# Reordering the first adaLN modulation: scale rows and row scaling ahead of the shift projection, with the matching load order and waits

A Trainium2 kernel in raw Bass, reviewed for correctness before it was run.

## The reference

~~~python
import jax, jax.numpy as jnp
from jax import lax
import numpy as np
D_MODEL = 1024
BATCH = 1
SEQ = 1024
DEPTH = 1
CHUNK = 64
HEAD_DIM = 64
RWKV_WIDTH = D_MODEL // 2
ATT_WIDTH = D_MODEL - RWKV_WIDTH
MIX_WIDTH = RWKV_WIDTH + ATT_WIDTH
RWKV_HEADS = RWKV_WIDTH // HEAD_DIM
ATT_HEADS = ATT_WIDTH // HEAD_DIM
KV_HEADS = 2
GROUP = ATT_HEADS // KV_HEADS
KV_WIDTH = KV_HEADS * HEAD_DIM
WINDOW = 128
WINDOW_CHUNKS = WINDOW // CHUNK
DECAY_LORA = 32
ICLR_LORA = 32
VALUE_LORA = 32
GATE_LORA = 96
D_FF = 2816
CONV_WIDTH = 3
N_ATT_COLS = ATT_WIDTH + 2 * KV_WIDTH
N_RWKV_COLS0 = 3 * RWKV_WIDTH + DECAY_LORA + ICLR_LORA + GATE_LORA
N_RWKV_COLS = N_RWKV_COLS0 + VALUE_LORA
N_IN0 = N_ATT_COLS + N_RWKV_COLS0
N_IN = N_ATT_COLS + N_RWKV_COLS
RMS_EPS = 1e-6
LNX_EPS = 64e-5
NEG_INF = -1e30
kernel_name = "hybrid_rwkv7_swa_sink_convffn_adaln"
def rms_norm(x, gain, eps=RMS_EPS):
    xf = x.astype(jnp.float32)
    y = xf * lax.rsqrt(jnp.mean(xf * xf, axis=-1, keepdims=True) + eps)
    return (y * gain.astype(jnp.float32)).astype(x.dtype)
def modulate(h, shift, scale):
    return h * (1 + scale[:, None, :]) + shift[:, None, :]
def shift_prev(t, n=1):
    pad = [(0, 0)] * t.ndim
    pad[1] = (n, 0)
    return jnp.pad(t, pad)[:, :t.shape[1]]
def rwkv7_scan(r, w, k, v, a, b):
    B, S, H, N = r.shape
    def step(state, inp):
        r_t, w_t, k_t, v_t, a_t, b_t = inp
        sa = jnp.einsum('bhvk,bhk->bhv', state, a_t)
        state = (state * w_t[:, :, None, :] + sa[..., None] * b_t[:, :, None, :]
                 + v_t[..., None] * k_t[:, :, None, :])
        y_t = jnp.einsum('bhvk,bhk->bhv', state, r_t)
        return state, y_t
    tm = lambda t: jnp.moveaxis(t, 1, 0)
    s0 = jnp.zeros((B, H, N, N), jnp.float32)
    _, y = lax.scan(step, s0, (tm(r), tm(w), tm(k), tm(v), tm(a), tm(b)))
    return jnp.moveaxis(y, 0, 1)
def rwkv7_time_mix(p, mu, w0, w_up, a0, a_up, v0, v_up, g_up, k_k, k_a, r_k, lnx_g, lnx_b, v_first):
    B, S, _ = p.shape
    f32 = lambda t: t.astype(jnp.float32)
    heads = lambda t: t.reshape(B, S, RWKV_HEADS, HEAD_DIM)
    p = p + (shift_prev(p) - p) * mu
    W = RWKV_WIDTH
    r, k, v = p[..., :W], p[..., W:2 * W], p[..., 2 * W:3 * W]
    o = 3 * W
    w_lo = p[..., o:o + DECAY_LORA]; o += DECAY_LORA
    a_lo = p[..., o:o + ICLR_LORA]; o += ICLR_LORA
    g_lo = p[..., o:o + GATE_LORA]; o += GATE_LORA
    w_log = -jax.nn.softplus(-(w0 + jnp.tanh(w_lo) @ w_up)) - 0.5
    decay = jnp.exp(-jnp.exp(f32(w_log)))
    if v0 is None:
        v_first = v
    else:
        v_lo = p[..., o:o + VALUE_LORA]
        v = v + (v_first - v) * jax.nn.sigmoid(v0 + v_lo @ v_up)
    a = jax.nn.sigmoid(a0 + a_lo @ a_up)
    g = jax.nn.sigmoid(g_lo) @ g_up
    kk = heads(f32(k * k_k))
    kk = kk / jnp.maximum(jnp.linalg.norm(kk, axis=-1, keepdims=True), 1e-12)
    k = k * (1 + (a - 1) * k_a)
    rh, kh, vh, ah = heads(f32(r)), heads(f32(k)), heads(f32(v)), heads(f32(a))
    y = rwkv7_scan(rh, heads(decay), kh, vh, -kk, kk * ah)
    mean = jnp.mean(y, axis=-1, keepdims=True)
    var = jnp.mean(jnp.square(y - mean), axis=-1, keepdims=True)
    y = ((y - mean) * lax.rsqrt(var + LNX_EPS)).reshape(B, S, W) * f32(lnx_g) + f32(lnx_b)
    bonus = jnp.sum(rh * kh * f32(r_k), axis=-1, keepdims=True) * vh
    y = y + bonus.reshape(B, S, W)
    return (y * f32(g)).astype(p.dtype), v_first
def window_blocks(t):
    parts = [shift_prev(t, j) for j in range(WINDOW_CHUNKS - 1, 0, -1)] + [t]
    return jnp.concatenate(parts, axis=2)
def swa_sink_attention(q, k, v, q_gain, k_gain, sinks):
    B, S, _ = q.shape
    nC = S // CHUNK
    q = rms_norm(q.reshape(B, S, ATT_HEADS, HEAD_DIM), q_gain)
    k = rms_norm(k.reshape(B, S, KV_HEADS, HEAD_DIM), k_gain)
    qc = q.reshape(B, nC, CHUNK, KV_HEADS, GROUP, HEAD_DIM)
    kw = window_blocks(k.reshape(B, nC, CHUNK, KV_HEADS, HEAD_DIM))
    vw = window_blocks(v.reshape(B, nC, CHUNK, KV_HEADS, HEAD_DIM))
    s = jnp.einsum('bcqhgd,bckhd->bhgcqk', qc, kw,
                   preferred_element_type=jnp.float32) * (HEAD_DIM ** -0.5)
    chunk_idx = jnp.arange(nC)[:, None]
    key_blk = jnp.arange(WINDOW_CHUNKS * CHUNK)[None, :] // CHUNK
    valid = chunk_idx >= (WINDOW_CHUNKS - 1 - key_blk)
    s = jnp.where(valid[:, None, :], s, NEG_INF)
    sink = sinks.astype(jnp.float32).reshape(KV_HEADS, GROUP)[None, :, :, None, None, None]
    m = jnp.maximum(jnp.max(s, axis=-1, keepdims=True), sink)
    pe = jnp.exp(s - m)
    denom = jnp.sum(pe, axis=-1, keepdims=True) + jnp.exp(sink - m)
    probs = (pe / denom).astype(v.dtype)
    o = jnp.einsum('bhgcqk,bckhd->bcqhgd', probs, vw)
    return o.reshape(B, S, ATT_WIDTH)
def conv_ffn(h, w_up, conv_w, conv_b, w_down):
    u = h @ w_up
    acc = u * conv_w[CONV_WIDTH - 1] + conv_b
    for j in range(CONV_WIDTH - 1):
        acc = acc + shift_prev(u, CONV_WIDTH - 1 - j) * conv_w[j]
    gate, up = acc[..., :D_FF], acc[..., D_FF:]
    return (jax.nn.silu(gate) * up) @ w_down
def setup_inputs(seed: int = 0) -> dict:
    key = jax.random.key(seed)
    ks = iter(jax.random.split(key, 40))
    nrm = lambda shape, scale: jax.random.normal(next(ks), shape, jnp.float32) * scale
    uni = lambda shape, lo, hi: jax.random.uniform(next(ks), shape, jnp.float32, lo, hi)
    L, L1 = DEPTH, DEPTH - 1
    return {
        "x": nrm((BATCH, SEQ, D_MODEL), 1.0),
        "c": nrm((BATCH, D_MODEL), 1.0),
        "ada_w": nrm((L, D_MODEL, 6 * D_MODEL), D_MODEL ** -0.5),
        "ada_b": nrm((L, 6 * D_MODEL), 0.02),
        "norm_mix_g": 1.0 + nrm((L, D_MODEL), 0.02),
        "norm_ffn_g": 1.0 + nrm((L, D_MODEL), 0.02),
        "w_in0": nrm((D_MODEL, N_IN0), D_MODEL ** -0.5),
        "w_in": nrm((L1, D_MODEL, N_IN), D_MODEL ** -0.5),
        "shift_mu0": uni((N_RWKV_COLS0,), 0.0, 1.0),
        "shift_mu": uni((L1, N_RWKV_COLS), 0.0, 1.0),
        "rwkv_w0": uni((L, RWKV_WIDTH), -6.0, -1.0),
        "rwkv_w_up": nrm((L, DECAY_LORA, RWKV_WIDTH), DECAY_LORA ** -0.5),
        "rwkv_a0": nrm((L, RWKV_WIDTH), 0.1),
        "rwkv_a_up": nrm((L, ICLR_LORA, RWKV_WIDTH), ICLR_LORA ** -0.5),
        "rwkv_v0": nrm((L1, RWKV_WIDTH), 0.1),
        "rwkv_v_up": nrm((L1, VALUE_LORA, RWKV_WIDTH), VALUE_LORA ** -0.5),
        "rwkv_g_up": nrm((L, GATE_LORA, RWKV_WIDTH), GATE_LORA ** -0.5),
        "rwkv_k_k": 0.85 + nrm((L, RWKV_WIDTH), 0.05),
        "rwkv_k_a": 1.0 + nrm((L, RWKV_WIDTH), 0.05),
        "rwkv_r_k": nrm((L, RWKV_HEADS, HEAD_DIM), 0.1),
        "rwkv_lnx_g": 1.0 + nrm((L, RWKV_WIDTH), 0.02),
        "rwkv_lnx_b": nrm((L, RWKV_WIDTH), 0.02),
        "attn_q_gain": 1.0 + nrm((L, HEAD_DIM), 0.02),
        "attn_k_gain": 1.0 + nrm((L, HEAD_DIM), 0.02),
        "attn_sinks": nrm((L, ATT_HEADS), 1.0),
        "w_out": nrm((L, MIX_WIDTH, D_MODEL), MIX_WIDTH ** -0.5),
        "ffn_w_up": nrm((L, D_MODEL, 2 * D_FF), D_MODEL ** -0.5),
        "ffn_conv_w": nrm((L, CONV_WIDTH, 2 * D_FF), CONV_WIDTH ** -0.5),
        "ffn_conv_b": nrm((L, 2 * D_FF), 0.02),
        "ffn_w_down": nrm((L, D_FF, D_MODEL), D_FF ** -0.5),
    }
def reference(x, c, ada_w, ada_b, norm_mix_g, norm_ffn_g, w_in0, w_in, shift_mu0, shift_mu,
              rwkv_w0, rwkv_w_up, rwkv_a0, rwkv_a_up, rwkv_v0, rwkv_v_up, rwkv_g_up, rwkv_k_k,
              rwkv_k_a, rwkv_r_k, rwkv_lnx_g, rwkv_lnx_b, attn_q_gain, attn_k_gain, attn_sinks,
              w_out, ffn_w_up, ffn_conv_w, ffn_conv_b, ffn_w_down):
    cond = jax.nn.silu(c)
    v_first = None
    for l in range(DEPTH):
        first = l == 0
        mod = cond @ ada_w[l] + ada_b[l]
        sh1, sc1, g1, sh2, sc2, g2 = jnp.split(mod, 6, axis=-1)
        h = modulate(rms_norm(x, norm_mix_g[l]), sh1, sc1)
        proj = h @ (w_in0 if first else w_in[l - 1])
        q = proj[..., :ATT_WIDTH]
        k = proj[..., ATT_WIDTH:ATT_WIDTH + KV_WIDTH]
        v = proj[..., ATT_WIDTH + KV_WIDTH:N_ATT_COLS]
        attn_out = swa_sink_attention(q, k, v, attn_q_gain[l], attn_k_gain[l], attn_sinks[l])
        rwkv_out, v_first = rwkv7_time_mix(
            proj[..., N_ATT_COLS:], shift_mu0 if first else shift_mu[l - 1],
            rwkv_w0[l], rwkv_w_up[l], rwkv_a0[l], rwkv_a_up[l],
            None if first else rwkv_v0[l - 1], None if first else rwkv_v_up[l - 1],
            rwkv_g_up[l], rwkv_k_k[l], rwkv_k_a[l], rwkv_r_k[l], rwkv_lnx_g[l], rwkv_lnx_b[l], v_first)
        mix = jnp.concatenate([rwkv_out, attn_out], axis=-1) @ w_out[l]
        x = x + g1[:, None, :] * mix
        h = modulate(rms_norm(x, norm_ffn_g[l]), sh2, sc2)
        x = x + g2[:, None, :] * conv_ffn(h, ffn_w_up[l], ffn_conv_w[l], ffn_conv_b[l], ffn_w_down[l])
    return x
_drawn_inputs = setup_inputs
def setup_inputs(seed=0):
    import zlib
    import numpy as np
    out = dict(_drawn_inputs(seed))
    spreads = {}
    factors = {'norm_mix_g': 6.203,
     'norm_ffn_g': 26.699,
     'rwkv_a0': 6.382,
     'rwkv_lnx_g': 200.0,
     'rwkv_lnx_b': 200.0,
     'attn_q_gain': 40.494,
     'attn_k_gain': 35.539,
     'attn_sinks': 8.0,
     'ffn_conv_b': 32.845,
     'rwkv_w_up': 7.912,
     'rwkv_k_k': 33.483}
    for name, (base, spread) in spreads.items():
        noise = np.random.default_rng([zlib.crc32(name.encode()), seed]).standard_normal(out[name].shape)
        drawn = base * np.exp(spread * noise) if base else spread * noise
        out[name] = __import__('jax').numpy.asarray(drawn.astype(out[name].dtype))
    for name, factor in factors.items():
        out[name] = (out[name] * factor).astype(out[name].dtype)
    return out
~~~

## The kernel before

This version passed the check below.

Parts that the change does not touch are left out, as marked.

~~~python
import math
from contextlib import ExitStack
import numpy as np
import concourse.bass as bass
from concourse import mybir
F32 = mybir.dt.float32
F32R = mybir.dt.float32r
ALU = mybir.AluOpType
ACT = mybir.ActivationFunctionType
AX_X = mybir.AxisListType.X
P = 128
D = 1024
S = 1024
KT = D // P
HALF = 512
CH = 64
HD = 64
RW = 512
NJ = RW // P
FF = 2816
NF = FF // P
NIN = 20
NADA = 48
NATT = 6
RMS_EPS = 1e-6
LNX_EPS = 64e-5
DEC = math.exp(-0.5)
NEG = -1e30
DL, IL, GL = 32, 32, 96
NCP = HALF // P
NLEV = 5
NQ = 2 * NCP
V_MU, V_ADAB, V_GMIX, V_GFFN = 0, 20, 68, 76
V_GAIN, V_EPS, V_LEPS, V_SINK = 84, 89, 90, 91
V_TINY, V_CONV = 95, 96
V_N = V_CONV + NF * 2 * 4
J_W0, J_A0, J_KK, J_KA, J_RK, J_G, J_B, J_N = 0, 1, 2, 3, 4, 5, 6, 8
C_ID, C_BLK, C_ONE, C_M4, C_OFF1, C_OFF1T, C_LEV, C_RST = 0, 1, 2, 3, 7, 8, 9, 14
C_N = C_RST + 4
AHEAD = {
# ... lines 41 to 45 left out
def constants():
# ... lines 47 to 56 left out
    reset = np.tile((np.arange(HALF) % CH != 0)[None, :], (P, 1))
    return np.concatenate([m.astype(np.float32) for m in mats] + [reset.astype(np.float32)], axis=1)
def build(nc, xT, condc, condb, adaw0, adaw, vecs, consts, win, loraw, jvecs, wout, wup, wdown, outT):
    with ExitStack() as ctx:
        sems = {}
        def sem(name):
            if name not in sems:
                sems[name] = ctx.enter_context(nc.semaphore(name))
# ... lines 65 to 69 left out
        projD = nc.dram_tensor("projD", (NIN - NATT, P, S), F32, kind="Internal").ap()
        mixD = nc.dram_tensor("mixD", (KT, P, S), F32, kind="Internal").ap()
        x1D = nc.dram_tensor("x1D", (KT, P, S), F32, kind="Internal").ap()
        A0 = -(-nc.sbuf_base // 32) * 32 / 1024.0
        ctx.enter_context(nc.sbuf_tensor("arena", [P, 206 * 256], F32))
        vec = at("vec", A0 + 0, [P, V_N])
        jv = at("jv", A0 + 2.5, [P, NJ * J_N])
        omu = at("omu", A0 + 1.5, [P, NIN])
        mod = at("mod", A0 + 1.75, [P, NADA])
        modA = at("modA", A0 + 2, [P, 2 * KT])
        omka = at("omka", A0 + 2.25, [P, 1])
        ccol = at("ccol", A0 + 2.375, [P, KT])
        sbias = at("sbias", A0 + 2.4375, [P, KT])
        con = at("con", A0 + 3, [P, C_N * P])
        wraw = at("wraw", A0 + 13, [P, 2, 1024])
        whi = at("whi", A0 + 21, [P, 2, 1024], F32R)
        wlo = at("wlo", A0 + 29, [P, 2, 1024], F32R)
        B = A0 + 37
        HI = at("HI", B, [P, KT, S], F32R)
        LO = at("LO", B + 32, [P, KT, S], F32R)
        X = at("X", B + 64, [P, KT, S])
# ... lines 91 to 93 left out
        sqt = at("sqt", B + 120, [P, 2, S])
        rstd = at("rstd", B + 128, [P, S])
        sqa = at("sqa", B + 132, [P, S])
        adas = at("adas", B + 136, [P, KT, D])
        srow = at("srow", B + 116, [1, D])
        pr = at("pr", B + 136, [P, 2, S])
        mst = at("mst", B + 64, [P, 2, S])
# ... lines 101 to 105 left out
        DW = NF // 2 * P
# ... lines 107 to 143 left out
        assert o[0] <= A0 + 206, o[0]
        o[0] = B + 64
        aqkv = alloc("aqkv", [P, NATT, CH + S])
        asq = alloc("asq", [P, 2, HALF])
        assert o[0] <= B + 96
        o[0] = B + 144
        asd = alloc("asd", [P, 2, HALF])
        stg = alloc("stg", [P, 2, 512])
        sb_s = alloc("sb_s", [P, 2, 4, P])
        pe_ = alloc("pe_", [P, 2, 4, P])
        pt = alloc("pt", [P, 2, 4, P])
        vn = alloc("vn", [P, 2, P])
        sm = alloc("sm", [P, 2, 5, 4])
        negc = alloc("negc", [P, P])
        assert o[0] <= B + 168.5
        ps = ctx.enter_context(nc.psum_tensor("ps", [P, 8, HALF], F32))
        def cm(n, k=1):
            return con[:, n * P:(n + k) * P]
        ident, blk, ones = cm(C_ID), cm(C_BLK), cm(C_ONE)
        def two(b):
            return ps[:, b:b + 2, :].rearrange("p a b -> p (a b)")
        T_OUT, T_UP = NIN, NIN + KT
        block = ctx.enter_context(nc.Block())
        @block.sync
        def _(sp):
            for name, n in AHEAD.items():
                for full in ((name + "0", name + "1") if name.endswith("_out") and name != "y_out" else (name,)):
                    sp.sem_inc(sem(full), n)
            sp.dma_start(vec[:, :], vecs).then_inc(sem("vec_in"), 16)
            sp.dma_start(ccol[:, :], condc).then_inc(sem("ccol_in"), 16)
            for t in range(KT):
                sp.dma_start(X[:, t, :], xT[t]).then_inc(sem(f"x_in{t}"), 16)
                if t == 5:
                    sp.dma_start(cond[:, :], condb).then_inc(sem("cond_in"), 16)
                if t == 3:
                    sp.dma_start(con[:, 0:3 * P], consts[:, 0:3 * P]).then_inc(sem("sums_in"), 16)
            for k in range(0, KT, 4):
                sp.dma_start(adas[:, k:k + 4, :], adaw0[k:k + 4].rearrange("a p d -> p a d")).then_inc(sem(f"adas_in{k // 4}"), 16)
            for t in range(KT):
                if t >= 4:
                    wait(sp, "ada_used", t - 3)
                sp.dma_start(adat[:, t % 4, :], adaw[t]).then_inc(sem(f"ada_in{t % 4}"), 16)
                if t == 1:
                    for p in range(2):
                        sp.dma_start(wraw[:, p, :], win[p]).then_inc(sem(f"w_in{p}"), 16)
            sp.dma_start(con[:, 3 * P:], consts[:, 3 * P:]).then_inc(sem("con_in"), 16)
            def load_ada(n, s):
                wait(sp, "ada_used", n - 3)
                sp.dma_start(adat[:, s, :], adaw[n]).then_inc(sem(f"ada_in{s}"), 16)
            def load_w(src, tile, p, n):
                wait(sp, "wlo_made", n)
                sp.dma_start(wraw[:, p, :], src[tile]).then_inc(sem(f"w_in{p}"), 16)
            def in_proj(i, ada=False, store=False, last=False):
                for p in range(2):
                    if ada:
                        for s in range(4):
                            load_ada(8 + i * 8 + 4 * p + s, s)
                    if not last:
                        load_w(win, i * 2 + 2 + p, p, i * 2 + 1 + p)
                    else:
                        load_w(wout, p, p, i * 2 + 1 + p)
                    if store:
                        wait(sp, "evac", i * 2 + 1 + p)
                        sp.dma_start(projD[i * 2 + p - NATT], pr[:, p, :]).then_inc(sem(f"proj_out{p}"), 16)
            with sp.Fori(0, 3) as i:
                in_proj(i, ada=True)
            in_proj(3, ada=True, store=True)
            with sp.Fori(4, 9) as i:
                in_proj(i, store=True)
            in_proj(9, store=True, last=True)
            for p in range(2):
                wait(sp, f"proj_out{p}", 16 * (NIN - NATT) // 2)
            wait(sp, "tile_mm", NIN)
            sp.dma_start(lwa[:, :], projD[0]).then_inc(sem("lora_in"), 16)
            sp.dma_start(lg[:, :], projD[1]).then_inc(sem("lora_in"), 16)
            sp.dma_start(jv[:, :], jvecs).then_inc(sem("jv_in"), 16)
            def load_half(j, hf):
                sp.dma_start(rkv[hf][:, :, :], projD[bass.ds(j * 3 + 2, 3), :, hf * HALF:(hf + 1) * HALF].rearrange("a p s -> p a s")).then_inc(sem(f"rkv_in{hf}"), 16)
                sp.dma_start(lw[hf][:, :, :], loraw[j]).then_inc(sem(f"rkv_in{hf}"), 16)
            def store_y(j, hf):
                wait(sp, "y_ready", j * 2 + hf + 1)
# ... lines 225 to 254 left out
            def out_proj(i, last):
# ... lines 256 to 258 left out
                for p in range(2):
                    if not last:
                        load_w(wout, i * 2 + 2 + p, p, i * 2 + 1 + p + T_OUT)
                    else:
                        load_w(wup, p, p, i * 2 + 1 + p + T_OUT)
                    wait(sp, "x1_made", i * 2 + p + 1)
                    sp.dma_start(x1D[i * 2 + p], X[:, bass.ds(i * 2 + p, 1), :].rearrange("p a s -> p (a s)") ).then_inc(sem("x1_store"), 16)
            with sp.Fori(0, KT // 2 - 1) as i:
                out_proj(i, False)
            out_proj(KT // 2 - 1, True)
            def load_down(d, hf):
                sp.dma_start(draw[hf][:, :], wdown[d, :, hf * DW:(hf + 1) * DW]).then_inc(sem(f"wd_in{hf}"), 16)
            wait(sp, "rstd", 2)
            load_down(0, 0)
            wait(sp, "x1_store", 16 * KT)
            sp.dma_start(x1in[:, :], x1D[0]).then_inc(sem("x1_in"), 16)
            with sp.Fori(0, NF - 1) as f:
                for p in range(2):
                    load_w(wup, f * 2 + 2 + p, p, f * 2 + 1 + p + T_UP)
            wait(sp, "act_made", NF)
            load_down(0, 1)
            with sp.Fori(0, KT - 1) as d:
                for hf in range(2):
                    wait(sp, "down_mm", d * 2 + hf + 1)
                    load_down(d + 1, hf)
                wait(sp, "y2_made", d + 1)
                sp.dma_start(outT[d], x1in[:, :]).then_inc(sem("out_out"), 16)
                wait(sp, "out_out", d * 16 + 16)
                sp.dma_start(x1in[:, :], x1D[d + 1]).then_inc(sem("x1_in"), 16)
            wait(sp, "y2_made", KT)
            sp.dma_start(outT[KT - 1], x1in[:, :]).then_inc(sem("out_out"), 16)
            wait(sp, "out_out", 16 * KT)
        @block.scalar
        def _(act):
            def squares():
                for t in range(KT):
                    wait(act, f"x_in{t}", 16)
                    if t >= 2:
                        wait(act, "sq_sum", t - 1)
                    act.activation(sqt[:, t % 2, :], X[:, t, :], ACT.Square).then_inc(sem("sq"), 1)
            def squares1(t):
                wait(act, "x1_made", t + 1)
                wait(act, "sq_sum", KT + t - 1)
                act.activation(sqt[:, t % 2, :], X[:, t, :], ACT.Square).then_inc(sem("sq"), 1)
            def norm(n):
                wait(act, "ssq_mm", n + 1)
                act.activation(rstd[:, :], two(4), ACT.Ln, bias=vec[:, V_EPS:V_EPS + 1], scale=1.0 / D).then_inc(sem("rms_ln"), 1)
                wait(act, "rms_ln", n + 1)
                act.activation(rstd[:, :], rstd[:, :], ACT.Exp, scale=-0.5).then_inc(sem("rstd"), 1)
                if n == 1:
                    wait(act, "tile_mm", T_UP)
                shift = 24 * n
                for t in range(KT):
                    wait(act, "h_scaled", n * KT + t + 1)
                    bias = mod[:, shift + t:shift + t + 1]
                    act.activation(HI[:, t, :], X[:, t, :], ACT.Identity, bias=bias).then_inc(sem("h_hi"), 1)
                    if t % 2:
                        act.activation(X[:, t, :], X[:, t, :], ACT.Identity, bias=bias).then_inc(sem("h_made"), 1)
            def split_hi(p, nth, tiles_before):
                wait(act, f"w_in{p}", nth)
                wait(act, "tile_mm", tiles_before)
                act.activation(whi[:, p, :], wraw[:, p, :], ACT.Copy).then_inc(sem("whi_made"), 1)
            wait(act, "ccol_in", 16)
            act.activation(ccol[:, :], ccol[:, :], ACT.Silu).then_inc(sem("ccol"), 1)
            act.preload_act_table_set("natural_log_exp_and_others")
            wait(act, "vec_in", 16)
            squares()
            wait(act, "cond_in", 16)
            act.activation(cond[:, :], cond[:, :], ACT.Silu).then_inc(sem("cond"), 1)
            act.preload_act_table_set("natural_log_exp_and_others")
            for p in range(2):
                wait(act, f"w_in{p}", 16)
                act.activation(whi[:, p, :], wraw[:, p, :], ACT.Copy).then_inc(sem("whi_made"), 1)
            norm(0)
            def exps(c, e):
                wait(act, "s_nmax", c + 1)
                wait(act, "p_mm", c - 1)
                for g in range(4):
                    act.activation(pe_[:, e, g, :], sb_s[:, e, g, :], ACT.Exp, bias=sm[:, e, 1, g:g + 1],
                                   scale=HD ** -0.5, accum_out=sm[:, e, 3, g:g + 1]).then_inc(sem("p_exp"), 1)
                act.activation(sm[:, e, 4, :], sm[:, e, 2, :], ACT.Exp).then_inc(sem("sink_exp"), 1)
            def pt_evac(c, e):
                wait(act, "p_mm", c + 1)
                wait(act, "o_mm", c - 1)
                act.activation(pt[:, e, :, :].rearrange("p a b -> p (a b)"), ps[:, 6, :], ACT.Copy).then_inc(sem("pt"), 1)
            def head_std(t):
                for hf in range(2):
                    wait(act, "qn_mm", t * 2 + hf + 1)
                    wait(act, "qn", t * 2 + hf - 1)
                    act.activation(asd[:, hf, :], ps[:, 4 + hf, :], ACT.Ln, bias=vec[:, V_EPS:V_EPS + 1], scale=1.0 / HD).then_inc(sem("qln"), 1)
                    wait(act, "qln", t * 2 + hf + 1)
                    act.activation(asd[:, hf, :], asd[:, hf, :], ACT.Exp, scale=-0.5).then_inc(sem("qsd"), 1)
# ... lines 351 to 394 left out
            def sigmoids(it, j):
# ... lines 396 to 399 left out
                act.preload_act_table_set("natural_log_exp_and_others")
            def gate_and_squares(it, first=False):
                wait(act, "kkr", it + 1)
                act.activation(h["ksq"], h["kk"], ACT.Square).then_inc(sem("ksq"), 1)
# ... lines 404 to 412 left out
            def kk_norm(it):
                wait(act, "kss_mm", it + 1)
                act.activation(h["nrm"], ps[:, 7, :], ACT.Ln, bias=vec[:, V_TINY:V_TINY + 1]).then_inc(sem("kln"), 1)
                wait(act, "kln", it + 1)
                act.activation(h["nrm"], h["nrm"], ACT.Exp, scale=-0.5).then_inc(sem("nrm"), 1)
# ... lines 418 to 431 left out
            def y_var(it):
                wait(act, "yvar_mm", it + 1)
                act.activation(h["ysq"], ps[:, 6, :], ACT.Ln, bias=vec[:, V_LEPS:V_LEPS + 1], scale=1.0 / HD).then_inc(sem("yln"), 1)
                wait(act, "yln", it + 1)
                act.activation(h["ysq"], h["ysq"], ACT.Exp, scale=-0.5).then_inc(sem("sd"), 1)
            def step(j, par, first=False, second=False, last=False):
                it = j * 2 + par
                jn = j if par == 0 else j + 1
                for cp in range(NCP):
                    wait(act, "nat_mm", it * NCP + cp + 1)
                    act.activation(nat[par][:, cp, :, :].rearrange("p a b -> p (a b)"), ps[:, cp, :], ACT.Copy).then_inc(sem("nat"), 1)
                if not first and not second:
                    y_var(it - 2)
                if not last:
# ... lines 446 to 509 left out
            def up(f, more):
                for p in range(2):
                    wait(act, "tile_mm", T_UP + f * 2 + p + 1)
                    wait(act, "act_made", f)
                    c = V_CONV + (f * 2 + p) * 4
                    act.activation(gu[:, p, :], two(2 * p + 4 * up.par), ACT.Identity,
                                   bias=vec[:, bass.ds(c + 3, 1)], scale=vec[:, bass.ds(c + 2, 1)]).then_inc(sem("conv0"), 1)
                    if more:
                        split_hi(p, 16 * (NIN // 2 + KT // 2) + f * 16 + 32, T_UP + f * 2 + p + 1)
                if not more:
                    act_hi(2, 3)
                wait(act, "convolved", f * 2 + 1)
                act.activation(gu[:, 0, :], gu[:, 0, :], ACT.Silu).then_inc(sem("silu"), 1)
            down_hi(0, 16)
            with act.Fori(0, NF // 2 - 1) as i:
                for par in range(2):
                    up.par = par
                    up(i * 2 + par, True)
            up.par = 0
            up(NF - 2, True)
            wait(act, "wlo_made", T_UP + 2 * NF)
            act_hi(0, 2)
            up.par = 1
            up(NF - 1, False)
            act_hi(3, NF // 2)
            down_hi(1, 16)
            act_hi(NF // 2, NF)
            with act.Fori(1, KT) as d:
                for hf in range(2):
                    down_hi(hf, d * 16 + 16)
        @block.vector
        def _(dve):
            def lo_row(n, t):
                wait(dve, "h_hi", n * KT + t + 1)
                dve.scalar_tensor_tensor(out=LO[:, t, :], in0=X[:, t, :], scalar=mod[:, 24 * n + t:24 * n + t + 1],
                                         in1=HI[:, t, :].bitcast(F32), op0=ALU.add, op1=ALU.subtract).then_inc(sem("h_lo"), 1)
            def scaled_row(n, t):
                dve.scalar_tensor_tensor(out=X[:, t, :], in0=X[:, t, :], scalar=modA[:, n * KT + t:n * KT + t + 1],
                                         in1=rstd[:, :], op0=ALU.mult, op1=ALU.mult).then_inc(sem("h_scaled"), 1)
                if t % 2:
                    lo_row(n, t - 1)
            def add_squares(t, p):
                wait(dve, "sq", t + 1)
                wait(dve, "sq_sum", t)
                dve.tensor_tensor(sqa[:, :], sqa[:, :], sqt[:, p, :], ALU.add).then_inc(sem("sq_sum"), 1)
            dve.memset(sqa[:, :], 0.0).then_inc(sem("sq_zero"), 1)
            wait(dve, "vec_in", 16)
            dve.tensor_scalar(omu[:, :], vec[:, V_MU:V_MU + NIN], -1.0, 1.0, ALU.mult, ALU.add).then_inc(sem("omu"), 1)
            dve.tensor_scalar(sbias[:, :], vec[:, V_ADAB + KT:V_ADAB + 2 * KT], 1.0, None, ALU.add).then_inc(sem("sbias"), 1)
            wait(dve, "sq_zero", 1)
            for t in range(KT):
                add_squares(t, t % 2)
            def ada(n, s, nth):
                wait(dve, f"ada_in{s}", nth)
                wait(dve, "ada_used", n)
                dve.scalar_tensor_tensor(out=junk[:, :], in0=adat[:, s, :], scalar=1.0, in1=cond[:, :], op0=ALU.mult,
                                         op1=ALU.mult, accum_out=mod[:, bass.ds(n + KT, 1)]).then_inc(sem("ada_used"), 1)
            wait(dve, "shift_mm", 1)
            dve.tensor_copy(srow[:, :], ps[0:1, 6:8, :].rearrange("p a b -> p (a b)")).then_inc(sem("shift_row"), 1)
            wait(dve, "shift_cols", 1)
            dve.tensor_tensor(mod[:, 0:KT], ps[:, 6, 0:KT], vec[:, V_ADAB:V_ADAB + KT], ALU.add).then_inc(sem("shift"), 1)
            wait(dve, "sbias", 1)
            wait(dve, "cond", 1)
            wait(dve, "shift", 1)
            for t in range(KT):
                ada(t, t % 4, t // 4 * 16 + 16)
                wait(dve, "ada_used", t + 1)
                dve.scalar_tensor_tensor(out=modA[:, t:t + 1], in0=mod[:, KT + t:KT + t + 1], scalar=sbias[:, t:t + 1],
                                         in1=vec[:, V_GMIX + t:V_GMIX + t + 1], op0=ALU.add, op1=ALU.mult).then_inc(sem("modA"), 1)
                if t == 0:
                    wait(dve, "rstd", 1)
                wait(dve, "modA", t + 1)
                scaled_row(0, t)
            def head_norm(t):
                for hf in range(2):
                    wait(dve, "qsd", t * 2 + hf + 1)
                    w = aqkv[:, t, CH + hf * HALF:CH + (hf + 1) * HALF]
                    dve.scalar_tensor_tensor(out=w, in0=w, scalar=vec[:, bass.ds(V_GAIN + t, 1)], in1=asd[:, hf, :],
                                             op0=ALU.mult, op1=ALU.mult).then_inc(sem("qn"), 1)
            def ada4(i, p):
                for s in range(4):
                    ada(8 + i * 8 + 4 * p + s, s, 32 + i * 32 + 16 * p + 16)
            def mix(i, p):
                wait(dve, "unmixed", i * 2 + p + 1 - NATT)
                dve.scalar_tensor_tensor(out=pr[:, p, 1:S], in0=two(2 * p)[:, 0:S - 1],
                                         scalar=vec[:, bass.ds(V_MU + i * 2 + p, 1)], in1=pr[:, p, 1:S],
                                         op0=ALU.mult, op1=ALU.add).then_inc(sem("evac"), 1)
            def scores(c, e):
                b0 = e * 256
                dve.tensor_copy(sb_s[:, e, :, :].rearrange("p (g a) b -> p g (a b)", g=2),
                                ps[:, 4:6, b0:b0 + 256]).then_inc(sem("s_ev"), 1)
            def softmax_in(c, e):
                wait(dve, "s_ev", c + 1)
                if isinstance(c, int) and c == 0:
                    dve.memset(sb_s[:, e, :, 0:CH], NEG).then_inc(sem("s_first"), 1)
                    wait(dve, "s_first", 1)
                dve.tensor_reduce(sm[:, e, 0, :], sb_s[:, e, :, :], AX_X, ALU.max).then_inc(sem("s_small"), 1)
                wait(dve, "s_small", c * 3 + 1)
                dve.scalar_tensor_tensor(out=sm[:, e, 0, :], in0=sm[:, e, 0, :], scalar=HD ** -0.5,
                                         in1=vec[:, V_SINK:V_SINK + 4], op0=ALU.mult, op1=ALU.max).then_inc(sem("s_small"), 1)
                wait(dve, "s_small", c * 3 + 2)
                dve.tensor_tensor(sm[:, e, 2, :], vec[:, V_SINK:V_SINK + 4], sm[:, e, 0, :], ALU.subtract).then_inc(sem("s_small"), 1)
                wait(dve, "s_small", c * 3 + 3)
                dve.tensor_scalar(sm[:, e, 1, :], sm[:, e, 0, :], -1.0, None, ALU.mult).then_inc(sem("s_nmax"), 1)
            def attn_round(rnd, c):
                wait(dve, "s_qk", rnd + 1)
                scores(c, 0)
                scores(c + 1, 1)
                softmax_in(c, 0)
# ... lines 619 to 622 left out
            def probs(c, e):
                wait(dve, "p_exp", c * 4 + 4)
                wait(dve, "sink_exp", c + 1)
                dve.tensor_tensor(sm[:, e, 3, :], sm[:, e, 3, :], sm[:, e, 4, :], ALU.add).then_inc(sem("den"), 1)
                wait(dve, "den", c * 2 + 1)
                dve.reciprocal(sm[:, e, 4, :], sm[:, e, 3, :]).then_inc(sem("den"), 1)
# ... lines 629 to 665 left out
            wait(dve, "ada_used", NADA - KT)
            dve.tensor_tensor(mod[:, 16:48], mod[:, 16:48], vec[:, V_ADAB + 16:V_ADAB + 48], ALU.add).then_inc(sem("mod"), 1)
            wait(dve, "tile_mm", NIN)
            for p in range(2):
# ... lines 670 to 685 left out
            def decay_sum(it):
                wait(dve, "lora_ev", it * 3 + 1)
                dve.tensor_tensor_scan(h["cs"], cm(C_RST, 4), h["sg"], 0.0, ALU.mult, ALU.add).then_inc(sem("cs"), 1)
            def k_scaled(it, j, hf):
                r, k, v = rows(j, hf)
                wait(dve, "lora_ev", it * 3 + 2)
                wait(dve, "km_parts", it * 3)
                dve.tensor_scalar(omka[:, :], jcol(j, J_KA), -1.0, 1.0, ALU.mult, ALU.add).then_inc(sem("km_parts"), 1)
                wait(dve, "km_parts", it * 3 + 1)
                dve.tensor_scalar(h["km"], h["aa"], jcol(j, J_KA), omka[:, 0:1], ALU.mult, ALU.add).then_inc(sem("km_parts"), 1)
                wait(dve, "km_parts", it * 3 + 2)
                dve.tensor_tensor(h["km"], k, h["km"], ALU.mult).then_inc(sem("km_parts"), 1)
# ... lines 698 to 708 left out
            def keep(it, j, par):
                wait(dve, "lora_ev", it * 3 + 3)
                wait(dve, "bon", it + 1)
                dve.tensor_scalar(g1[par][:, :], h["gg"], jcol(j, J_G), None, ALU.mult).then_inc(sem("kept"), 1)
                dve.scalar_tensor_tensor(out=g2[par][:, :], in0=h["bon"], scalar=jcol(j, J_B), in1=h["gg"], op0=ALU.add, op1=ALU.mult).then_inc(sem("kept"), 1)
                dve.tensor_copy(pend[par][:, :], pb[:, :].rearrange("p (c t) -> p c t", t=65)[:, :, 64]).then_inc(sem("kept"), 1)
            def state(it, par, c):
                wait(dve, "s_mm", it * 8 + c + 1)
                for hh in range(2):
                    d = slice(64 * hh, 64 * hh + 64)
                    dve.scalar_tensor_tensor(out=sh[d, c + 1, d], in0=sh[d, c, d], scalar=pend[par][d, c:c + 1],
                                             in1=ps[d, 5, d], op0=ALU.mult, op1=ALU.add).then_inc(sem("s"), 1)
                wait(dve, "s", it * 16 + 2 * c + 2)
            def first_state(it, par):
                wait(dve, "kept", it * 3 + 3)
                wait(dve, "y_mm", it * NCP)
                if par == 0:
                    dve.memset(sh[:, 0, :], 0.0).then_inc(sem("s0"), 1)
                else:
                    dve.tensor_copy(sh[:, 0, :], sh[:, 8, :]).then_inc(sem("s0"), 1)
                wait(dve, "s0", it + 1)
# ... lines 730 to 734 left out
            def output2(it, par):
                dve.tensor_tensor(h["yo"], h["yo"], g1[par][:, :], ALU.mult).then_inc(sem("y_parts"), 1)
                wait(dve, "y_parts", it * 2 + 2)
                dve.tensor_tensor(h["yo"], h["yo"], g2[par][:, :], ALU.add).then_inc(sem("y_ready"), 1)
            def y_centre(it):
                wait(dve, "ymean_mm", it + 1)
                dve.scalar_tensor_tensor(out=h["yc"], in0=ps[:, 6, :], scalar=-1.0 / HD, in1=h["y"], op0=ALU.mult, op1=ALU.add).then_inc(sem("yc"), 1)
            def t1_evac(it, lev, gq):
                wait(dve, "t1_mm", it * 2 * NLEV + 2 * lev + gq + 1)
                dve.tensor_tensor(T1[:, 4 * gq:4 * gq + 4, :], ps[:, gq, :].rearrange("p (a b) -> p a b", b=P),
                                  bc(cm(C_LEV + lev), 4), ALU.mult).then_inc(sem("t1"), 1)
            def dx_evac(it, lev, gq):
                g4 = slice(4 * gq, 4 * gq + 4)
                wait(dve, "dx_mm", it * 2 * NLEV + 2 * lev + gq + 1)
                if lev < NLEV - 1:
                    dve.tensor_tensor(Xi[:, g4, :], ps[:, gq, :].rearrange("p (a b) -> p a b", b=P), Xi[:, g4, :], ALU.add).then_inc(sem("xi"), 1)
                dve.tensor_tensor(XiT[:, g4, :], ps[:, 2 + gq, :].rearrange("p (a b) -> p a b", b=P), XiT[:, g4, :], ALU.add).then_inc(sem("xit"), 1)
            def step(j, par, first=False, second=False, last=False):
                it = j * 2 + par
                jn = j if par == 0 else j + 1
                for q in range(NQ):
                    wait(dve, "am_mm", it * NQ + q + 1)
# ... lines 757 to 771 left out
                for lev in range(NLEV):
                    z = not first and lev < 4
                    t1_evac(it, lev, 0)
                    if z:
# ... lines 776 to 827 left out
            def residual(i, p):
                wait(dve, "tile_mm", T_OUT + i * 2 + p + 1)
                wait(dve, f"xin_in{p}", i * 16 + 16)
                dve.scalar_tensor_tensor(out=X[:, i * 2 + p, :], in0=two(2 * p), scalar=mod[:, bass.ds(16 + i * 2 + p, 1)],
                                         in1=xin[:, p, :], op0=ALU.mult, op1=ALU.add).then_inc(sem("x1_made"), 1)
            with dve.Fori(0, KT // 2) as i:
                for p in range(2):
                    residual(i, p)
                    add_squares(KT + i * 2 + p, p)
            wait(dve, "mod", 1)
            dve.scalar_tensor_tensor(out=modA[:, KT:2 * KT], in0=mod[:, 32:40], scalar=1.0,
                                     in1=vec[:, V_GFFN:V_GFFN + KT], op0=ALU.add, op1=ALU.mult).then_inc(sem("modA"), 1)
            wait(dve, "x1_store", 16 * KT)
            wait(dve, "modA", KT + 1)
            wait(dve, "rstd", 2)
            for t in range(KT):
                scaled_row(1, t)
            def up(f, par):
                for p in range(2):
# ... lines 847 to 849 left out
                    dve.scalar_tensor_tensor(out=gu[:, p, 1:S], in0=u[:, 0:S - 1], scalar=vec[:, bass.ds(c + 1, 1)],
                                             in1=gu[:, p, 1:S], op0=ALU.mult, op1=ALU.add).then_inc(sem("conv1"), 1)
                    wait(dve, "conv1", f * 2 + p + 1)
                    dve.scalar_tensor_tensor(out=gu[:, p, 2:S], in0=u[:, 0:S - 2], scalar=vec[:, bass.ds(c, 1)],
                                             in1=gu[:, p, 2:S], op0=ALU.mult, op1=ALU.add).then_inc(sem("convolved"), 1)
                wait(dve, "silu", f + 1)
                wait(dve, "convolved", f * 2 + 2)
# ... lines 857 to 875 left out
            def y2(d, p):
                wait(dve, "down_mm", d * 2 + 2)
                wait(dve, "x1_in", d * 16 + 16)
                dve.scalar_tensor_tensor(out=x1in[:, :], in0=two(2 * p), scalar=mod[:, bass.ds(40 + d, 1)],
                                         in1=x1in[:, :], op0=ALU.mult, op1=ALU.add).then_inc(sem("y2_made"), 1)
            def down_tile(d, p):
                down_lo(0, d * 2 + 3)
# ... lines 883 to 890 left out
        def _(pool):
# ... lines 892 to 901 left out
            def split_lo(p, n):
                wait(pool, "whi_made", n)
                pool.tensor_tensor(wlo[:, p, :], wraw[:, p, :], whi[:, p, :].bitcast(F32), ALU.subtract).then_inc(sem("wlo_made"), 1)
            split_lo(0, 1)
            split_lo(1, 2)
# ... lines 907 to 932 left out
            def scaled(it, j, hf):
# ... lines 934 to 946 left out
                pool.tensor_tensor(q4(h["bh"]), bkv[:, :, 0], pend_b, ALU.mult).then_inc(sem("ended"), 1)
            def step(j, par, last=False):
                it = j * 2 + par
                jn = j if par == 0 else j + 1
# ... lines 951 to 953 left out
                for g in range(2):
                    g4 = slice(4 * g, 4 * g + 4)
                    wait(pool, "x0a", it * 4 + 2 * g + 2)
                    pool.tensor_tensor(Xi[:, g4, :], Xi[:, g4, :], ident.unsqueeze(1).to_broadcast([P, 4, P]), ALU.add).then_inc(sem("x0"), 1)
                    pool.tensor_tensor(XiT[:, g4, :], XiT[:, g4, :], ident.unsqueeze(1).to_broadcast([P, 4, P]), ALU.add).then_inc(sem("x0"), 1)
                if not last:
                    scaled(it + 1, jn, 1 - par)
# ... lines 961 to 987 left out
        def _(pe):
# ... lines 989 to 1002 left out
            def first_tiles(even, odd, n):
                for k in range(KT):
                    wait(pe, odd if k % 2 else even, n + k // 2 + 1)
                    for p in range(2):
                        tile_k(p, 2 * p, k)
# ... lines 1008 to 1051 left out
            for k in range(KT):
                if k % 4 == 0:
                    wait(pe, f"adas_in{k // 4}", 16)
                for hf in range(2):
                    last = pe.matmul(ps[0:1, 6 + hf, :], ccol[:, k:k + 1], adas[:, k, hf * HALF:(hf + 1) * HALF], start=(k == 0), stop=(k == KT - 1))
            last.then_inc(sem("shift_mm"), 1)
            wait(pe, "shift_row", 1)
            for t in range(KT):
                last = pe.matmul(ps[:, 6, t:t + 1], srow[0:1, t * P:(t + 1) * P], ones[0:1, 0:1], start=(t == 0), stop=True, skip_group_check=True)
            last.then_inc(sem("shift_cols"), 1)
            wait(pe, "wlo_made", 2)
            first_tiles("h_lo", "h_lo_odd", 0)
# ... lines 1064 to 1099 left out
            def u_mm(it, par, c):
# ... lines 1101 to 1105 left out
                if c:
                    wait(pe, "s", it * 16 + 2 * c)
                pe.matmul(ps[r, 4, 0:P], wd_[par][:, cp, 0, r], sh[:, c, :], start=False, stop=True, skip_group_check=True).then_inc(sem("u_mm"), 1)
            def s_mm(it, par, c):
                cp, e = c // 2, c % 2
                r = slice(64 * e, 64 * e + 64)
                pe.matmul(ps[:, 5, 0:P], nat[par][r, cp, 1, :], nat[par][r, cp, 0, :], start=True, stop=False, skip_group_check=True)
                wait(pe, "u", it * 8 + c + 1)
                pe.matmul(ps[:, 5, 0:P], nat[par][r, cp, 2, :], us[r, cp, :], start=False, stop=True, skip_group_check=True).then_inc(sem("s_mm"), 1)
            def y_mm(it, par, cp):
                if cp:
# ... lines 1117 to 1144 left out
            def dx_mm(it, par, lev, gq):
# ... lines 1146 to 1151 left out
                last.then_inc(sem("dx_mm"), 1)
            def step(j, par, first=False, second=False, last=False):
                it = j * 2 + par
                jn = j if par == 0 else j + 1
# ... lines 1156 to 1165 left out
                for q in range(NQ):
# ... lines 1167 to 1172 left out
                    pe.matmul(ps[:, q % 4, 0:256], bk[r, cp, 0, :], ar[r, cp, :, :].rearrange("p a b -> p (a b)"), start=True, stop=True, skip_group_check=True)
                    pe.matmul(ps[:, q % 4, 256:512], ar[r, cp, 0, :], bk[r, cp, :, :].rearrange("p a b -> p (a b)"), start=False, stop=True, skip_group_check=True).then_inc(sem("am_mm"), 1)
                if not first and not second:
                    y_var(it - 2)
# ... lines 1177 to 1302 left out
            with pe.Fori(1, NF // 2) as i:
                up_tiles(i, 0)
                up_tiles(i, 1)
            def down_tile(d, p, first=False):
                wait(pe, "y2_made", d - 1)
                for k in range(NF):
# ... lines 1309 to 1311 left out
                    if first:
                        wait(pe, "act_lo_odd" if k % 2 else "act_lo", k // 2 + 1)
                    wh, wl = dhi[hf][:, kk * P:(kk + 1) * P], dlo[hf][:, kk * P:(kk + 1) * P]
                    for n, (w, rows) in enumerate(((wh, actH), (wh, actL), (wl, actH))):
# ... lines 1316 to 1326 left out
def kernel(**inputs):
# ... lines 1328 to 1330 left out
    A = {k: np.asarray(v) for k, v in inputs.items()}
# ... lines 1332 to 1362 left out
    vecs = np.concatenate([mu, cols(A["ada_b"][0]), cols(A["norm_mix_g"][0]), cols(A["norm_ffn_g"][0]),
                           *[np.tile(A["attn_q_gain"][0], 2)[:, None]] * 4, np.tile(A["attn_k_gain"][0], 2)[:, None],
# ... lines 1365 to 1391 left out
    for name, a in arrays.items():
        aps[name] = nc.dram_tensor(name, a.shape, _mybir.dt.from_np(a.dtype), kind="ExternalInput").ap()
    aps["outT"] = nc.dram_tensor("outT", (KT, P, S), F32, kind="ExternalOutput").ap()
# ... lines 1395 to 1399 left out
~~~

## The change

The first normalisation needs a scale and a shift from the adaLN projection. The scale rows only need the `adat` tiles, so these and the first `win` tiles are now loaded ahead of the large `adas` block. VectorE computes `modA` and scales all eight rows of `X` while `adas` is still arriving. The shift row is turned into columns afterwards, ScalarE waits on `shift` before it uses `mod[:, 0:KT]` as a bias, and the even `LO` rows follow in their own loop.

~~~diff
--- before.py
+++ after.py
@@ -176,17 +176,16 @@
                 if t == 5:
                     sp.dma_start(cond[:, :], condb).then_inc(sem("cond_in"), 16)
                 if t == 3:
                     sp.dma_start(con[:, 0:3 * P], consts[:, 0:3 * P]).then_inc(sem("sums_in"), 16)
-            for k in range(0, KT, 4):
-                sp.dma_start(adas[:, k:k + 4, :], adaw0[k:k + 4].rearrange("a p d -> p a d")).then_inc(sem(f"adas_in{k // 4}"), 16)
             for t in range(KT):
                 if t >= 4:
                     wait(sp, "ada_used", t - 3)
                 sp.dma_start(adat[:, t % 4, :], adaw[t]).then_inc(sem(f"ada_in{t % 4}"), 16)
-                if t == 1:
-                    for p in range(2):
-                        sp.dma_start(wraw[:, p, :], win[p]).then_inc(sem(f"w_in{p}"), 16)
+            for p in range(2):
+                sp.dma_start(wraw[:, p, :], win[p]).then_inc(sem(f"w_in{p}"), 16)
+            for k in range(0, KT, 4):
+                sp.dma_start(adas[:, k:k + 4, :], adaw0[k:k + 4].rearrange("a p d -> p a d")).then_inc(sem(f"adas_in{k // 4}"), 16)
             sp.dma_start(con[:, 3 * P:], consts[:, 3 * P:]).then_inc(sem("con_in"), 16)
             def load_ada(n, s):
                 wait(sp, "ada_used", n - 3)
                 sp.dma_start(adat[:, s, :], adaw[n]).then_inc(sem(f"ada_in{s}"), 16)
@@ -306,8 +305,10 @@
                 wait(act, "rms_ln", n + 1)
                 act.activation(rstd[:, :], rstd[:, :], ACT.Exp, scale=-0.5).then_inc(sem("rstd"), 1)
                 if n == 1:
                     wait(act, "tile_mm", T_UP)
+                else:
+                    wait(act, "shift", 1)
                 shift = 24 * n
                 for t in range(KT):
                     wait(act, "h_scaled", n * KT + t + 1)
                     bias = mod[:, shift + t:shift + t + 1]
@@ -542,12 +543,12 @@
             def lo_row(n, t):
                 wait(dve, "h_hi", n * KT + t + 1)
                 dve.scalar_tensor_tensor(out=LO[:, t, :], in0=X[:, t, :], scalar=mod[:, 24 * n + t:24 * n + t + 1],
                                          in1=HI[:, t, :].bitcast(F32), op0=ALU.add, op1=ALU.subtract).then_inc(sem("h_lo"), 1)
-            def scaled_row(n, t):
+            def scaled_row(n, t, lo=True):
                 dve.scalar_tensor_tensor(out=X[:, t, :], in0=X[:, t, :], scalar=modA[:, n * KT + t:n * KT + t + 1],
                                          in1=rstd[:, :], op0=ALU.mult, op1=ALU.mult).then_inc(sem("h_scaled"), 1)
-                if t % 2:
+                if t % 2 and lo:
                     lo_row(n, t - 1)
             def add_squares(t, p):
                 wait(dve, "sq", t + 1)
                 wait(dve, "sq_sum", t)
@@ -563,24 +564,26 @@
                 wait(dve, f"ada_in{s}", nth)
                 wait(dve, "ada_used", n)
                 dve.scalar_tensor_tensor(out=junk[:, :], in0=adat[:, s, :], scalar=1.0, in1=cond[:, :], op0=ALU.mult,
                                          op1=ALU.mult, accum_out=mod[:, bass.ds(n + KT, 1)]).then_inc(sem("ada_used"), 1)
-            wait(dve, "shift_mm", 1)
-            dve.tensor_copy(srow[:, :], ps[0:1, 6:8, :].rearrange("p a b -> p (a b)")).then_inc(sem("shift_row"), 1)
-            wait(dve, "shift_cols", 1)
-            dve.tensor_tensor(mod[:, 0:KT], ps[:, 6, 0:KT], vec[:, V_ADAB:V_ADAB + KT], ALU.add).then_inc(sem("shift"), 1)
             wait(dve, "sbias", 1)
             wait(dve, "cond", 1)
-            wait(dve, "shift", 1)
             for t in range(KT):
                 ada(t, t % 4, t // 4 * 16 + 16)
                 wait(dve, "ada_used", t + 1)
                 dve.scalar_tensor_tensor(out=modA[:, t:t + 1], in0=mod[:, KT + t:KT + t + 1], scalar=sbias[:, t:t + 1],
                                          in1=vec[:, V_GMIX + t:V_GMIX + t + 1], op0=ALU.add, op1=ALU.mult).then_inc(sem("modA"), 1)
-                if t == 0:
-                    wait(dve, "rstd", 1)
-                wait(dve, "modA", t + 1)
-                scaled_row(0, t)
+            wait(dve, "rstd", 1)
+            wait(dve, "modA", KT)
+            for t in range(KT):
+                scaled_row(0, t, lo=False)
+            wait(dve, "shift_mm", 1)
+            dve.tensor_copy(srow[:, :], ps[0:1, 6:8, :].rearrange("p a b -> p (a b)")).then_inc(sem("shift_row"), 1)
+            wait(dve, "shift_cols", 1)
+            dve.tensor_tensor(mod[:, 0:KT], ps[:, 6, 0:KT], vec[:, V_ADAB:V_ADAB + KT], ALU.add).then_inc(sem("shift"), 1)
+            wait(dve, "shift", 1)
+            for t in range(0, KT, 2):
+                lo_row(0, t)
             def head_norm(t):
                 for hf in range(2):
                     wait(dve, "qsd", t * 2 + hf + 1)
                     w = aqkv[:, t, CH + hf * HALF:CH + (hf + 1) * HALF]
~~~

## The check

The check is the build for the chip, then a run in the instruction-level simulator with its race detector on. The run must end, and the outputs must be finite and agree with the reference within bounds. The ways it can end:

A. it passes
B. a data race: two accesses to the same memory (SBUF, PSUM or DRAM) that nothing orders, a PSUM bank conflict among them
C. a semaphore race: a wait that different increments can meet, or an increment or clear that is not ordered with a wait and can change what the wait sees
D. deadlock or hang: instructions wait on each other for ever, whether the build finds the cycle, the simulator stops, or the run times out
E. NaN or inf turns up in an output or on the way
F. wrong values: finite, but they differ from the reference by more than the check allows
G. a read of memory that was never written or still holds another tile's data, or an access out of bounds
H. the build refuses the kernel: no space, an operand or instruction that the hardware rules do not allow, or a check of the builder such as low-precision accumulation
I. the chip stops the program with an error

## The review, before the run

**Cycle search.** This is the main risk, because the order on SP and VectorE changed.
- SP waits for `ada_used` up to 4 before it issues the `win` loads, and `adas` comes after those.
- `ada(0..3)` needs `ada_in0..3`, `cond` and `sbias`. `cond` needs `squares()`, which needs only the `X` loads and `add_squares`. None of these needs `win` or `adas`.
- ScalarE then waits on `w_in{p}`, makes `whi`, and runs `norm(0)` up to `rstd`.
- `norm(0)` needs `ssq_mm` from TensorE. If TensorE issued the shift block before that sum, the new VectorE order would deadlock: `shift_row` now comes after `wait(dve, "rstd", 1)`.
- The sum itself is in lines not shown. However, the shift block runs straight into `wait(pe, "wlo_made", 2)` and `first_tiles("h_lo", "h_lo_odd", 0)`, and those tiles need `rstd`. The sum must therefore precede the shift block.
- After `rstd`, VectorE issues eight `h_scaled`. It then waits for `shift_mm`, which needs only `adas_in0/1` beyond earlier work. `shift` releases ScalarE, `h_hi` releases `lo_row`, and no cycle remains.

**`mod[:, 0:KT]`.** VectorE writes it once with `.then_inc(sem("shift"), 1)`. ScalarE reads it as bias; `h_scaled` no longer implies it is ready, and the new `wait(act, "shift", 1)` closes that. VectorE waits on `shift` itself before `lo_row`. The `accum_out` columns 8..15 are disjoint from it.

**`modA`.** Eight increments meet `wait(dve, "modA", KT)`, and each one follows `wait(dve, "ada_used", t + 1)`. The later wait for `KT + 1` still counts nine.

**`X`.**
- `scaled_row` overwrites row t after VectorE has waited on `sq` for every t, so ScalarE's squares are finished.
- ScalarE reads row t after `h_scaled` t+1 and rewrites only odd rows.
- `lo_row` reads only even rows, after `h_hi` t+1.

**Counts.** `h_scaled` 8, `h_hi` 8, and `h_lo` 4 from `range(0, KT, 2)`, as before. In the second norm, `scaled_row(1, t)` keeps `lo=True`.

**`srow` at B+116.** This place deserves the least trust.
- `adat` is 16 KiB, and `cond` and `junk` are 4 KiB each. They exactly fill B+96..B+120, so `srow` very probably shares `junk`, though those lines are hidden.
- Formerly `srow` was finished before the first `junk` write. Now eight `junk` writes come first.
- The last of them is complete at `wait(dve, "ada_used", 8)`, before the `tensor_copy` to `srow`.
- The next `junk` write, `ada(8)`, follows `wait(dve, "shift_cols", 1)`, so TensorE has finished reading `srow`. Both directions are ordered.

**`adas` at B+136..B+168.** It aliases `pr` and the attention buffers.
- `pr` is evacuated from tiles that TensorE runs after the shift block.
- VectorE and ScalarE reach their attention work only after `shift`.
- Pool's part is not fully visible. Any Pool write there that leaned only on `h_scaled` would now be loose. The odd-row chain through `h_made` follows `shift`, and an unordered early write would already have raced before.

**`adat` slots.** The load for t=4 waits for `ada_used` 1, which already implies `ada_in0` reached 16. `load_ada(8)` waits for 5. No `ada_in` semaphore has two DMAs in flight at once.

**PSUM.** Banks 6 and 7 are written by TensorE, read after `shift_mm`, and bank 6 is rewritten only after `shift_row`. ScalarE's `Ln` reads banks 4 and 5, so it does not meet the bank collision described in the Trainium skill's "PSUM — Partial Sum Buffer". `first_tiles` uses banks 0 to 3.

**Numerics and build.** Every operand and formula is unchanged. There is no new tile, semaphore or instruction form.

Chances: A 93%, B 3%, C 0.5%, D 1.5%, E 0.5%, F 0.5%, G 0.5%, H 0.4%, I 0.1%.

Forecast: A

## The result

The version passed the check.

## Which parts matter

Each of these was run through the same check:

- the change without its part at lines 186 to 188 (from `if t == 1:`) of the kernel before: deadlocked ("DeadlockException: Deadlock detected! / simulate(): machine quiescent with 46 timeline(s) still parked — deadlock: /   core 0 I-1880: parked on SemWait { wait: SyncWait { sync_type: semaphore, id: 214, ant_name: Some("shift_mm"), wait_mode: sem_ge_imm, wait_value: Some(1), wait_reg: None }, receive_overhead_ns: 7 }")
- the change without its part at lines 567 to 573 (from `wait(dve, "shift_mm", 1)`) of the kernel before: deadlocked ("DeadlockException: Deadlock detected! / simulate(): machine quiescent with 52 timeline(s) still parked — deadlock: /   core 0 I-1830: parked on SemWait { wait: SyncWait { sync_type: semaphore, id: 215, ant_name: Some("shift_mm"), wait_mode: sem_ge_imm, wait_value: Some(1), wait_reg: None }, receive_overhead_ns: 7 }")
- the change without its part at lines 579 to 582 (from `if t == 0:`) of the kernel before: deadlocked ("DeadlockException: Deadlock detected! / simulate(): machine quiescent with 50 timeline(s) still parked — deadlock: /   core 0 I-1837: parked on SemWait { wait: SyncWait { sync_type: semaphore, id: 159, ant_name: Some("rstd"), wait_mode: sem_ge_imm, wait_value: Some(1), wait_reg: None }, receive_overhead_ns: 11 }")

## Why

The change touches three engine orders that must agree: SP's loads, VectorE's first normalisation and ScalarE's bias reads. The runs with a part left out decide the first two.

**Loads against scale rows.** In code order SP now waits for `ada_used` 1 to 4 inside the `adat` loop, then issues `win`, then `adas`. VectorE runs all eight `ada(t, ...)` trips before `wait(dve, "shift_mm", 1)`. These trips wait for `ada_in`, `sbias`, `cond` and VectorE's own `ada_used`, and none of the first four trips needs `win` or `adas`, so `ada_used` reaches 4 with neither `win` nor `adas` loaded.

The second run kept the old shift block in front of the trips. There VectorE waits for `shift_mm` before its first `ada`. TensorE makes `shift_mm` only after `adas_in0` and `adas_in1`, and SP loads `adas` only after `ada_used` 1. That is a cycle, and the tool reports a waiter on `shift_mm`.

**Row scaling outside the `ada` loop.** The third run kept `wait(dve, "rstd", 1)` in trip `t == 0`. VectorE stops after one `ada`, with `ada_used` at 1. SP passes its wait at t = 4 and stops at t = 5, which needs 2. The `win` loads come after that loop. ScalarE waits on `w_in0` before `norm(0)`, which makes `rstd`. The cycle closes, and the tool reports a waiter on `rstd` with value 1. That variant also has no shift block on VectorE, so `shift` would never have come either; it stops before that matters.

**The first run is weaker evidence.** Leaving out the part at lines 186 to 188 drops the new `adas` load while the old one stays deleted. `adas_in0` is then never raised, so TensorE never makes `shift_mm`. It shows that the load is needed, not that its new place is.

**The bias.** VectorE used to make `shift` before the first `h_scaled`, so ScalarE's wait on `h_scaled` implied that `mod[:, 0:KT]` was ready. Now `h_scaled` comes first, and `wait(act, "shift", 1)` restores the order. Without it, nothing visible would order ScalarE's read with VectorE's write (not run). Its position matters too: it follows the `rstd` increment. Ahead of it, ScalarE would wait for `shift` while VectorE waits for `rstd` before making `shift` (not run).

**The even `LO` rows.** `lo=False` keeps `lo_row` out of the early loop. With it left on, `scaled_row(0, 1)` would call `lo_row(0, 0)`, which waits for `h_hi` 1. ScalarE gives that only after `shift`, which VectorE makes later: a deadlock (not run). The separate `range(0, KT, 2)` loop keeps `h_lo` at four increments.

**Operands and numbers.** `wait(dve, "modA", KT)` covers all eight columns, and `add_squares` has waited for all eight `sq` before any row of `X` is overwritten. The formulas are unchanged.

**Not settled.** No run tests the `shift` wait or the `lo` flag alone. Whether `srow` shares bytes with `junk` cannot be read from the printed lines. No timing is shown.

## On a chip

The pass does not show that scaling the rows really hides the `adas` load. The Trainium skill's "DMA: Bandwidth & Descriptors" says that DMAs share the same 16 engines and are not ordered with one another, so the arrival order of `win` and `adas` may differ on a chip. By the code this should cost time only, since `w_in0`, `w_in1`, `adas_in0` and `adas_in1` each have their own wait.

## The review in hindsight

The forecast was right, and the cycle search decided it. The step that counts is that `ada(0..3)` needs `ada_in0..3`, `cond` and `sbias`, and "None of these needs `win` or `adas`". In the second and third runs this no longer holds for every trip, and the kernel deadlocks.

The deduction that TensorE's sum must precede the shift block was also sound. It followed from the visible adjacency of that block and `first_tiles`, without the hidden lines.

One small gap: the review did not say why the wait on `rstd` could not stay in trip `t == 0` of the `ada` loop. The printed code gives the cycle that the old loop would form with the new load order, `rstd` behind `w_in0` behind `ada_used` 2 behind `rstd`, and naming it would have shown how little freedom the order has. The review placed least trust in `srow`, which no run tests; the second and third runs failed over the order of waits, the first over a missing load.

## What to carry to other kernels

When a load is moved behind a wait on a consumer's progress, list everything that consumer waits for before it makes that progress, and check that none of it depends on the moved load. Here two loads moved, and each needed its own change on VectorE; leaving out either change gave a deadlock. When reading a run with a part left out, check first whether the part held the only copy of a load or an increment, because then a hang that comes from its absence says nothing about its position.
